# A change to a kernel

A Trainium2 kernel in Tile. Each change is traced through the code before it is run; then its result is given, and at the end why.

## The inputs

From the reference program:

~~~python
D_MODEL = 1024
BATCH = 1
SEQ = 1024
DEPTH = 1
N_META = 16
CHUNK = 64
EPS = 1e-6
HG_HEADS = 4
HG_DIM = 128
HG_WIDTH = HG_HEADS * HG_DIM
GD_HEADS = 4
GD_DK = 128
GD_DV = 128
CONV_W = 4
N_GROUPS = 4
EXPERTS_PER_GROUP = 8
N_EXPERTS = N_GROUPS * EXPERTS_PER_GROUP
TOP_K_FINE = 2
D_FF_EXPERT = 512
MOE_BLOCK = 128
PROJ_SIZES = (HG_WIDTH, HG_WIDTH, HG_WIDTH, HG_WIDTH,
              GD_HEADS * GD_DK, GD_HEADS * GD_DK, GD_HEADS * GD_DV, GD_HEADS * GD_DV,
              GD_HEADS, GD_HEADS, D_MODEL, D_MODEL)
D_PROJ = sum(PROJ_SIZES)
kernel_name = 'hybrid_hgrn2_gdn_hmoe_block'
_drawn_inputs = setup_inputs
def setup_inputs(seed: int = 0) -> dict:
    key = jax.random.key(seed)
    ks = jax.random.split(key, 24)
    f32 = jnp.float32
    nrm = lambda k, shape, scale: jax.random.normal(k, shape, f32) * scale
    dt = jnp.exp(jax.random.uniform(ks[7], (DEPTH, GD_HEADS), f32, math.log(1e-3), math.log(1e-1)))
    return {
        'x': nrm(ks[0], (BATCH, SEQ, D_MODEL), 1.0),
        'meta_tokens': nrm(ks[1], (N_META, D_MODEL), 1.0),
        'hg_lb_logits': nrm(ks[2], (DEPTH + 1, HG_WIDTH), 0.5),
        'norm_mix_g': 1.0 + nrm(ks[3], (DEPTH, D_MODEL), 0.01),
        'w_in': nrm(ks[4], (DEPTH, D_MODEL, D_PROJ), D_MODEL ** -0.5),
        'gd_conv_w': nrm(ks[5], (DEPTH, CONV_W, 2 * GD_HEADS * GD_DK + GD_HEADS * GD_DV), CONV_W ** -0.5),
        'gd_A_log': jnp.log(jax.random.uniform(ks[6], (DEPTH, GD_HEADS), f32, 1.0, 16.0)),
        'gd_dt_bias': dt + jnp.log(-jnp.expm1(-dt)),
        'hg_norm_g': 1.0 + nrm(ks[8], (DEPTH, HG_DIM), 0.01),
        'gd_norm_g': 1.0 + nrm(ks[9], (DEPTH, GD_DV), 0.01),
        'hg_up': nrm(ks[10], (DEPTH, HG_WIDTH, D_MODEL), HG_WIDTH ** -0.5),
        'gd_up': nrm(ks[11], (DEPTH, GD_HEADS * GD_DV, D_MODEL), (GD_HEADS * GD_DV) ** -0.5),
        'w_out': nrm(ks[12], (DEPTH, D_MODEL, D_MODEL), D_MODEL ** -0.5),
        'norm_ffn_g': 1.0 + nrm(ks[13], (DEPTH, D_MODEL), 0.01),
        'router_group_w': nrm(ks[14], (DEPTH, D_MODEL, N_GROUPS), D_MODEL ** -0.5),
        'router_group_b': nrm(ks[15], (DEPTH, N_GROUPS), 0.01),
        'router_expert_w': nrm(ks[16], (DEPTH, D_MODEL, N_EXPERTS), D_MODEL ** -0.5),
        'router_expert_b': nrm(ks[17], (DEPTH, N_EXPERTS), 0.01),
        'w_gate': nrm(ks[18], (DEPTH, N_EXPERTS, D_MODEL, D_FF_EXPERT), D_MODEL ** -0.5),
        'w_up': nrm(ks[19], (DEPTH, N_EXPERTS, D_MODEL, D_FF_EXPERT), D_MODEL ** -0.5),
        'w_down': nrm(ks[20], (DEPTH, N_EXPERTS, D_FF_EXPERT, D_MODEL), D_FF_EXPERT ** -0.5),
        'final_norm_g': 1.0 + nrm(ks[21], (D_MODEL,), 0.01),
    }
def setup_inputs(seed=0):
    import zlib
    import numpy as np
    out = dict(_drawn_inputs(seed))
    spreads = {}
    factors = {'norm_mix_g': 13.736,
     'hg_norm_g': 37.228,
     'gd_norm_g': 31.992,
     'router_group_b': 64.0,
     'router_expert_b': 32.584,
     'final_norm_g': 30.106,
     'norm_ffn_g': 8.0,
     'router_group_w': 3.304,
     'router_expert_w': 3.322,
     'w_gate': 3.111,
     'w_up': 2.895,
     'w_down': 2.9}
    for name, (base, spread) in spreads.items():
        noise = np.random.default_rng([zlib.crc32(name.encode()), seed]).standard_normal(out[name].shape)
        drawn = base * np.exp(spread * noise) if base else spread * noise
        out[name] = jnp.asarray(drawn.astype(out[name].dtype))
    for name, factor in factors.items():
        out[name] = (out[name] * factor).astype(out[name].dtype)
    return out
~~~

## The kernel

This version passes the check below. Parts that the changes do not touch are left out, as marked.

~~~python
import math
from contextlib import ExitStack
import concourse.bass as bass
import concourse.tile as tile
from concourse import mybir
from concourse.masks import make_identity
from concourse._compat import with_exitstack
F32 = mybir.dt.float32
F32R = mybir.dt.float32r
I32 = mybir.dt.int32
I8 = mybir.dt.int8
AF = mybir.ActivationFunctionType
ALU = mybir.AluOpType
AX = mybir.AxisListType
PSUM = bass.MemoryType.PSUM
DRAM = bass.MemoryType.DRAM
P = 128
SEQ = 1024
NM = 16
T = SEQ + NM
D = 1024
KD = D // P
NH = 4
NC = SEQ // P
# ... lines 25 to 27 left out
def block_kernel(ctx, tc, x, meta_tokens, hg_lb_logits, norm_mix_g, w_in, gd_conv_w, gd_A_log, gd_dt_bias,
# ... lines 29 to 33 left out
    V = nc.vector
    x2 = x[0]
    w_in2 = w_in[0]
    const = ctx.enter_context(tc.tile_pool(name="const", bufs=1))
# ... lines 38 to 41 left out
    dr = ctx.enter_context(tc.tile_pool(name="dr", bufs=1, space=DRAM))
# ... lines 43 to 48 left out
    def split(hi, lo, src, eng=V):
        act(out=hi, in_=src, func=AF.Copy)
        return eng.tensor_tensor(out=lo, in0=src, in1=hi.bitcast(F32), op=ALU.subtract)
    def rowbc(ap, n):
        return bass.AP(tensor=ap.tensor, offset=ap.offset, ap=[[0, P], [1, n]])
# ... lines 54 to 65 left out
    mix = ctx.enter_context(tc.tile_pool(name="mix", bufs=1, side="right"))
    wp = ctx.enter_context(tc.tile_pool(name="wp", bufs=2, side="right"))
# ... lines 68 to 71 left out
    with tc.tile_pool(name="vw", bufs=1, side="right") as vw:
        gmix = vw.tile([P, D], F32, name="gmix")
        vws = []
        def vload(j):
            wr = vw.tile([P, KD, 260], F32, name="vwr", tag="vwr", bufs=2)
# ... lines 77 to 79 left out
            wh = vw.tile([P, KD, 260], F32R, name=f"vwh{j}")
            wl = vw.tile([P, KD, 260], F32R, name=f"vwl{j}")
# ... lines 82 to 84 left out
        for c in chunks:
# ... lines 86 to 89 left out
            src = meta_tokens if c == 0 else x2[(c - 1) * P:c * P]
# ... lines 91 to 110 left out
        for c in chunks:
# ... lines 112 to 114 left out
            for j in range(2):
                wh, wl = vws[j]
# ... lines 117 to 131 left out
        V.tensor_scalar(pq, pi, 31, None, op0=ALU.bitwise_and)
# ... lines 133 to 148 left out
        V.tensor_tensor(mf, af, cf, op=ALU.mult)
# ... lines 150 to 161 left out
        V.tensor_scalar(idb, jf, pf, None, op0=ALU.is_equal)
# ... lines 163 to 171 left out
    cols = const.tile([P, 72], F32, name="cols")
# ... lines 173 to 175 left out
    V.tensor_tensor(lmax, l0, l1, op=ALU.max)
# ... lines 177 to 189 left out
    V.tensor_scalar(lbb, lb, 0.5, 0.5, op0=ALU.mult, op1=ALU.add)
    hgg, gdg = cols[:, 56:57], cols[:, 57:58]
# ... lines 192 to 194 left out
    nc.sync.dma_start(out=dtb, in_=rowbc(gd_dt_bias, NH))
    negA = cb.tile([P, NH], F32, name="negA")
    pexp(negA, alog)
# ... lines 198 to 205 stand in the diff
    NT = SEQ // CB
    NB = NBB + NX
    BIG = 1.0e6
    def iota(name, n, base=0, step=1, cm=0):
        a = const.tile([P, n], I32, name=name + "i", tag="iotai")
# ... lines 211 to 215 left out
    io128 = iota("io128", P)
    iox = iota("iox", NX)
    thr = iota("thr", NT, base=CB, step=CB)
# ... lines 219 to 222 left out
    V.tensor_scalar(tri, io128, pid, None, op0=ALU.is_gt)
# ... lines 224 to 229 left out
        return bass.AP(tensor=a.tensor, offset=a.offset, ap=[[P, P], [CS, NC], [1, P]])
    def by_block(a):
        return bass.AP(tensor=a.tensor, offset=a.offset, ap=[[16 * P + 16, 64], [P, 16], [1, 16]])
# ... lines 233 to 236 left out
    h2_dr = dr.tile([SEQ + 1, D], F32, name="h2_dr")
# ... lines 238 to 241 left out
    def proj(col, blocks, evac):
        wr = wp.tile([P, KD, P], F32, name="wr", tag="wr", bufs=2)
        nc.sync.dma_start(out=wr, in_=w_in_v[:, :, col:col + P])
        wh = wp.tile([P, KD, P], F32R, name="wh", tag="wh")
        wl = wp.tile([P, KD, P], F32R, name="wl", tag="wl")
        lo = split(wh, wl, wr)
        for t0, n in blocks:
            ps = pj()
            for k in range(KD):
# ... lines 251 to 253 left out
                last = nc.tensor.matmul(ps[:, :n], wl[:, k], a, start=False, stop=(k == KD - 1))
# ... lines 255 to 264 left out
    def rs_(name, shape, bufs=2):
# ... lines 266 to 270 left out
    def headout(ops, bias, gcol, gate, dst):
# ... lines 272 to 284 left out
        lo, last = yield
# ... lines 286 to 299 left out
    def spill(dst, func, scale=1.0):
# ... lines 301 to 312 left out
    def gdn(h, lo):
# ... lines 314 to 357 left out
        V.tensor_reduce(out=ssk[0:NM, 0:1], in_=sqm, op=ALU.add, axis=AX.X)
# ... lines 359 to 368 left out
        V.tensor_scalar(ssk, ssk, EPS, None, op0=ALU.add)
# ... lines 370 to 394 left out
        nn, at = dg, dt_
        for q in range(4):
            p_ = pr("pkk")
            for c in range(2):
                cc = q * 2 + c
                nc.tensor.matmul(p_[:, c * 256:(c + 1) * 256], kq[:, cc, 0, :],
                                 kq[:, cc].rearrange("p a t -> p (a t)"), start=True, stop=True,
                                 skip_group_check=True)
# ... lines 403 to 413 left out
        V.memset(bass.AP(tensor=xb.tensor, offset=xb.offset, ap=[list(xb.ap[0]), [17, 16]]), 1.0)
# ... lines 415 to 421 left out
        for src, dst in ((xb, xx_dr[j]), (tb, t_dr[j])):
# ... lines 423 to 429 left out
        lo, after = yield
# ... lines 431 to 453 left out
        for m in (32, 64):
            nj = 64 // m
            for q in range(2):
# ... lines 457 to 468 left out
                for c in range(4):
                    for jj in range(nj):
# ... lines 471 to 474 left out
                        if m == 32:
                            nc.tensor.matmul(c3(pt)[r, c, l], xrr, y3[r, c, l], start=True, stop=True,
                                             skip_group_check=True)
# ... lines 478 to 519 left out
    def hgrn(h, lo):
# ... lines 521 to 535 left out
        off = 0
# ... lines 537 to 560 left out
        def blocks(n, of):
            ps = pr("hps")
            for c in range(NC):
                for b in range(4):
                    g = slice(c * P + b * 32, c * P + b * 32 + 32)
                    nc.tensor.matmul(ps[b * 32:b * 32 + 32, c * n:(c + 1) * n], kr[:, g], of(q[:, g]), start=True, stop=True,
                                     skip_group_check=True)
# ... lines 568 to 572 left out
        off = 0
# ... lines 574 to 648 left out
        V.scalar_tensor_tensor(al2, ga, 0.0, negAb, op0=ALU.max, op1=ALU.mult)
# ... lines 650 to 692 left out
        los.append([f() for f in todo[i]])
# ... lines 694 to 704 left out
    first = [0]
# ... lines 706 to 719 left out
    if "oa" in dbg:
        for kind, h in heads:
            nm, t_ = ("ob", ob_dr) if kind == "g" else ("oa", oa_dr)
# ... lines 723 to 726 left out
    hf_dr = dr.tile([SEQ + 1, D], F32, name="hf_dr")
    lg = const.tile([P, NC, 36], F32, name="lg")
    rp = ctx.enter_context(tc.tile_pool(name="rp", bufs=1))
    rawp = ctx.enter_context(tc.tile_pool(name="rawp", bufs=1))
# ... lines 731 to 733 left out
    def r_(name, shape, dt=F32):
        return rp.tile(shape, dt, name=name)
    def bc(a, shape):
        return a.to_broadcast(shape)
    GROUPS = ((0, 4), (4, 7), (7, 8))
    NA = 2 * NC
    ohe = r_("ohe", [P, 2, NC, NE])
    moh = r_("moh", [P, NC, NE], F32R)
# ... lines 742 to 747 stand in the diff
        V.tensor_reduce(out=mx, in_=vals, op=ALU.max, axis=AX.X)
        V.tensor_tensor(hot, vals, bc(mx[:, :, None], [P, HC, n]), op=ALU.is_equal)
        V.scalar_tensor_tensor(hot, hot, -100.0, bc(io128[:, None, 0:n], [P, HC, n]), op0=ALU.mult, op1=ALU.add)
        ix = r_(name + "ix", [P, HC])
        V.tensor_reduce(out=ix, in_=hot, op=ALU.min, axis=AX.X)
        V.tensor_tensor(hot, bc(ix[:, :, None], [P, HC, n]), bc(iom[:, None, 0:n], [P, HC, n]), op=ALU.is_equal)
# ... lines 754 to 773 stand in the diff
        l1 = first_max("s1" + h, sel, NE, ohe[:, 0, cs])
        V.scalar_tensor_tensor(sel, ohe[:, 0, cs], -2.0e30, sel, op0=ALU.mult, op1=ALU.add)
        l2 = first_max("s2" + h, sel, NE, ohe[:, 1, cs])
        V.tensor_tensor(ohb1.rearrange("p (a c) e -> p a c e", a=2)[:, :, cs], ohe[:, :, cs],
                        bc(tok1[:, None, cs, None], [P, 2, HC, NE]), op=ALU.mult)
        last = V.tensor_tensor(moh[:, cs], ohe[:, 0, cs], ohe[:, 1, cs], op=ALU.add)
        with tc.issue_after(last.ins):
            gd = r_("gd" + h, [P, HC, 4])
            V.tensor_tensor(gd, lgh[:, :, 0:4], bc(gmx[:, :, None], [P, HC, 4]), op=ALU.subtract)
            ge = r_("ge" + h, [P, HC, 4])
            pexp(ge.rearrange("p c g -> p (c g)"), gd.rearrange("p c g -> p (c g)"))
            d2 = r_("d2" + h, [P, HC])
# ... lines 786 to 788 left out
    off = r_("off", [P, NC + 1, NE])
    pos = r_("pos", [P, 2, NC])
    ohts = []
    f2 = lambda a: a.rearrange("p a c -> p (a c)")
    def place(c0, c1):
        HC, cs = c1 - c0, slice(c0, c1)
        if c0 == 0:
            ohts.extend(rp.tile([P, NC, P], F32R, name=f"oht{a}", tag=f"ohs{a}") for a in range(2))
        oht = ohts
        prk = pr("prk")
        mohf = moh[:, cs].rearrange("p c e -> p (c e)")
        nc.tensor.matmul(prk[:, 128:128 + HC * NE], ones, mohf, start=True, stop=True, skip_group_check=True)
# ... lines 801 to 806 stand in the diff
        rank = r_("rank" + str(c0), [P, HC, NE])
        V.tensor_tensor(rank, prk[:, 0:HC * NE].rearrange("p (c e) -> p c e", c=HC), off[:, cs], op=ALU.add)
        t4 = rp.tile([P, 2, HC, NE], F32, name="t4", tag="t4")
        V.tensor_tensor(t4, ohe[:, :, cs], bc(rank[:, None], [P, 2, HC, NE]), op=ALU.mult)
        V.tensor_reduce(out=pos[:, :, cs], in_=t4, op=ALU.add, axis=AX.X)
# ... lines 812 to 818 stand in the diff
    nc.sync.dma_start(out=gffn, in_=rowbc(norm_ffn_g, D))
    nc.sync.dma_start(out=hf_dr[0:1], in_=gffn[0:1])
    nc.sync.dma_start(out=h2_dr[0:1], in_=gffn[0:1])
    wrt = tl.tile([P, KD, 36], F32, name="wrt")
    nc.sync.dma_start(out=wrt[:, :, 0:4], in_=router_group_w[0].rearrange("(k p) n -> p k n", p=P))
    nc.sync.dma_start(out=wrt[:, :, 4:36], in_=router_expert_w[0].rearrange("(k p) n -> p k n", p=P))
    V.tensor_tensor(wrt, wrt, cols[:, 64:72, None].to_broadcast([P, KD, 36]), op=ALU.mult)
    brt = tl.tile([P, 36], F32, name="brt")
    nc.sync.dma_start(out=brt[:, 0:4], in_=rowbc(router_group_b, 4))
    nc.sync.dma_start(out=brt[:, 4:36], in_=rowbc(router_expert_b, 32))
    def bo(name, shape):
        return tl.tile(shape, F32R, name=name, tag="bo", bufs=2)
    def w3(load):
        wr = wp.tile([P, 8, P], F32, name="uw", tag="wr", bufs=2)
        load(wr)
        wh = wp.tile([P, 8, P], F32R, name="uwh", tag="wh")
        wl = wp.tile([P, 8, P], F32R, name="uwl", tag="wl")
        split(wh, wl, wr)
        return wh, wl
    def transposed(h2, hT, k0, k1):
        ps = pr("phT")
        for k in range(k0, k1):
            nc.tensor.transpose(out=ps[:, (k - k0) * P:(k - k0 + 1) * P], in_=h2[:, k * P:(k + 1) * P], identity=ident)
        act(out=hT[:, k0:k1], in_=c3(ps)[:, 0:k1 - k0], func=AF.Copy)
    D3 = 3 * D // 4
    def begin(h2):
        hT = wp.tile([P, KD, P], F32, name="hT", tag="wl")
        transposed(h2, hT, 0, 4)
        transposed(h2, hT, 4, 6)
        hf = wp.tile([P, D], F32, name="hff", tag="wh")
        ss = tl.tile([P, 2], F32, name="ss2", tag="ss2", bufs=2)
        act(out=hf[:, 0:D3], in_=h2[:, 0:D3], func=AF.Square, accum_out=ss[:, 0:1])
        V.tensor_scalar(ss[:, 0:1], ss[:, 0:1], 1.0 / D, EPS, op0=ALU.mult, op1=ALU.add)
        return hT, hf, ss
    def finish(cc, h2, hT, hf, ss):
# ... lines 854 to 867 stand in the diff
            nc.gpsimd.tensor_tensor(hf, hf, gffn, op=ALU.mult)
        else:
            V.scalar_tensor_tensor(hf, h2, rs, gffn, op0=ALU.mult, op1=ALU.mult)
        nc.sync.dma_start(out=hf_dr[ts], in_=hf)
        nc.sync.dma_start(out=h2_dr[ts], in_=h2)
    def routed(c0, c1):
        ges.append(choose(c0, c1))
        place(c0, c1)
    for hv in range(2):
        hs = slice(hv * H, (hv + 1) * H)
        if hv == 0:
            old = [rp.tile([P, 2, H], F32, name=f"old{a}", tag=f"ohs{a}") for a in range(2)]
        oh = rawp.tile([P, 8, H], F32R, name="oh", tag="oh")
        tgs = rawp.tile([P, 4, H], F32, name="tgs", tag="tg")
        ol = bo("ol", [P, 8, H])
        for k in range(8):
            t_ = wp.tile([P, H], F32, name="old", tag="st", bufs=3) if hv else old[k % 2][:, k // 2 % 2]
            nc.sync.dma_start(out=t_, in_=(oa_dr if k < 4 else ob_dr)[k % 4][:, hs])
            split(oh[:, k], ol[:, k], t_)
        mm = [mix.tile([P, 8, H], F32R, name=f"mm{g}", tag=f"xh{g}") for g in range(2)]
        for n in range(8):
# ... lines 889 to 892 left out
            wh, wl = w3(ldu)
# ... lines 894 to 914 left out
        for q in range(4):
            wo = bo("wo", [P, 2, 8, 256])
            for g in range(2):
                wr = wp.tile([P, 8, P], F32, name="wor", tag="wr", bufs=2)
                cs = slice(q * 256 + g * P, q * 256 + (g + 1) * P)
                nc.sync.dma_start(out=wr, in_=wo_v[:, :, cs])
                split(wo[:, 0, :, g * P:(g + 1) * P], wo[:, 1, :, g * P:(g + 1) * P], wr)
            qs = slice(q * 256, (q + 1) * 256)
            for c in range(4):
                ts = slice(c * P, (c + 1) * P)
# ... lines 925 to 932 left out
                if q == 3:
                    if c > 0:
                        finish(*pend)
                    if hv and c == 3:
                        ges.append(choose(*GROUPS[1]))
                    pend = (hv * 4 + c, h2s[c]) + begun
# ... lines 939 to 964 stand in the diff
    ohx = r_("ohx", [P, NE])
    nohx = r_("nohx", [P, NE])
    ktmp = r_("ktmp", [P, NE])
    kcol = r_("kcol", [P, 1])
    def pick(after):
        with tc.issue_after(after.ins):
            V.tensor_scalar(key[:, ND:], keys[:, ND:], float(-NE), None, op0=ALU.add)
            V.scalar_tensor_tensor(key[:, 0:ND], off[:, NC, 0:ND], float(NE), keys[:, 0:ND], op0=ALU.mult, op1=ALU.add)
            V.tensor_tensor(ktmp, key, ident[:, 0:NE], op=ALU.mult)
            V.tensor_reduce(out=kcol, in_=ktmp, op=ALU.add, axis=AX.X)
            V.tensor_scalar(ktmp, key, kcol, None, op0=ALU.is_gt)
            V.tensor_reduce(out=rank, in_=ktmp, op=ALU.add, axis=AX.X)
            V.tensor_scalar(perm, io128[0:NE, 0:NE], rank[0:NE], None, op0=ALU.is_equal)
            ps = pr("prk2")
            nc.tensor.matmul(ps[0:1, 0:NE], pid[0:NE], perm, start=True, stop=True, skip_group_check=True)
            V.tensor_copy(pei, ps[0:1, 0:NE])
            V.tensor_copy(pef, ps[0:1, 0:NE])
# ... lines 982 to 1002 stand in the diff
        with tc.issue_after(after.ins):
            for (c0, c1), ge in zip(GROUPS, ges):
                cs = slice(c0, c1)
                gs = r_("gs" + str(c0), [P, c1 - c0])
                V.tensor_reduce(out=gs, in_=ge, op=ALU.add, axis=AX.X)
                V.scalar_tensor_tensor(gs, wts[:, 1, cs], 1.0, gs, op0=ALU.add, op1=ALU.mult)
                V.reciprocal(wts[:, 0, cs], gs)
                V.tensor_tensor(wts[:, 1, cs], wts[:, 1, cs], wts[:, 0, cs], op=ALU.mult)
            V.tensor_copy(wtp[:, 0], wtf)
            V.tensor_tensor(wtp[:, 1], wtf, wtp[:, 0].bitcast(F32), op=ALU.subtract)
# ... lines 1013 to 1023 stand in the diff
        V.tensor_scalar(kcol, rank, float(ND) - 0.5, float(CB - CL), op0=ALU.is_lt, op1=ALU.mult)
        V.scalar_tensor_tensor(kcol, rank, float(NF) - 0.5, kcol, op0=ALU.is_gt, op1=ALU.mult)
        dsh = r_("dsh", [NE, NE], F32R)
        V.tensor_scalar(dsh, ident[0:NE, 0:NE], kcol[0:NE], None, op0=ALU.mult)
        psh = pr("psh")
# ... lines 1029 to 1041 stand in the diff
        V.tensor_reduce(out=nx, in_=gtx, op=ALU.add, axis=AX.X)
        zne = ktmp
        V.tensor_tensor(zne, nx, ohx, op=ALU.mult)
        xb = r_("xb", [P, 1])
        V.tensor_reduce(out=xb, in_=zne, op=ALU.add, axis=AX.X)
        V.tensor_scalar(xb, xb, 1.0, None, op0=ALU.max)
        V.tensor_tensor(nx, nx, zne, op=ALU.subtract)
        V.memset(zne, 0.0)
        xend = r_("xend", [P, NE])
        V.tensor_tensor_scan(xend, nx, zne, 0.0, op0=ALU.add, op1=ALU.add)
        V.tensor_scalar(xend, xend, xb, None, op0=ALU.add)
        xst = r_("xst", [P, NE])
        V.tensor_tensor(xst, xend, nx, op=ALU.subtract)
        V.tensor_tensor(xst, xst, nohx, op=ALU.mult)
        exs = r_("exs", [P, 2, NC])
        for a in range(2):
            t8 = rp.tile([P, NC, NE], F32, name="t8", tag="t4")
            V.tensor_tensor(t8, ohe[:, a], bc(xst[:, None, :], [P, NC, NE]), op=ALU.mult)
# ... lines 1060 to 1063 left out
        V.tensor_reduce(out=pb, in_=gt2, op=ALU.add, axis=AX.X)
        slot = r_("slot", [P, NA])
        V.scalar_tensor_tensor(slot, pb, -float(CB), posf, op0=ALU.mult, op1=ALU.add)
        blk = r_("blk", [P, NA])
        V.tensor_tensor(blk, pb, f2(exs), op=ALU.add)
        V.scalar_tensor_tensor(blk, pb, 0.0, blk, op0=ALU.is_gt, op1=ALU.mult)
# ... lines 1070 to 1075 left out
        V.tensor_tensor(ohc[:, :, 0:NX].rearrange("p (a c) b -> p a c b", a=2), ohb.rearrange("p (a c) b -> p a c b", a=2),
                        bc(tok1[:, None, :, None], [P, 2, NC, NX]), op=ALU.mult)
        for a in range(2):
            V.tensor_tensor(ohc[:, :, (a + 1) * NX:(a + 2) * NX], ohb, bc(wtp[:, a, :, None].bitcast(F32), [P, NA, NX]), op=ALU.mult)
        po = spread(oht, ohc, 3 * NX)
        rows(po[:, 0:NX], S1)
        V.tensor_copy(wsl[:, S1], po[:, NX:2 * NX])
        V.tensor_tensor(wsl[:, S1], wsl[:, S1], po[:, 2 * NX:], op=ALU.add)
        gt3 = rp.tile([1, NX, NE], F32, name="gt3", tag="ohb1")
        V.tensor_tensor(gt3, bc(xend[0:1, None, :], [1, NX, NE]), bc(iox[0:1, :, None], [1, NX, NE]), op=ALU.is_le)
        xe = r_("xe", [1, NX])
        V.tensor_reduce(out=xe, in_=gt3, op=ALU.add, axis=AX.X)
# ... lines 1088 to 1090 left out
        V.tensor_scalar(xei, xe, float(NE - 1), None, op0=ALU.min)
        V.tensor_scalar(nxi[:, 0:1], xend[0:1, NE - 1:NE], -1.0, 0.0, op0=ALU.add, op1=ALU.max)
        V.tensor_scalar(nxi[:, 1:2], xend[0:1, NE - 1:NE], 1.0, None, op0=ALU.is_gt)
    wg_e = w_gate[0].rearrange("e (p k) f -> e p (k f)", p=P)
# ... lines 1095 to 1104 stand in the diff
        nc.gpsimd.memset(xg, 0.0)
    raws = []
# ... lines 1107 to 1116 stand in the diff
    hxp = c3(hxp)
    hT = mo.tile([P, 2, 4, CB], F32R, name="hT")
    turn = {"h": 0, "l": 0, "x": 0, "p": 0, "y": 0}
    def next_(key, n):
        turn[key] += 1
# ... lines 1122 to 1127 stand in the diff
        ring.append(ring.pop(0))
# ... lines 1129 to 1150 stand in the diff
        xgv = xg.rearrange("t (p k) -> t k p", k=KD)
        for g in range(2):
            ps = pr("pxg")
            for k in range(4):
                nc.tensor.transpose(out=ps[:, k * P:k * P + CB], in_=xgv[:CB, g * 4 + k],
                                    identity=ident[:CB, :CB])
            last = split(xTh[:, g * 4:g * 4 + 4], xTl[:, g * 4:g * 4 + 4], c3(ps)[:, :, :CB])
        return xTh, xTl, last
    def stage_gu(xTs, load):
        pgu = []
        for j, src in enumerate((wg_e, wu_e)):
            pss = [pr("pgu") if i and j else psp.tile([P, 512], F32, name="pgu", tag="pj") for i in range(len(xTs))]
            for q in range(2):
                wq = wload(load, src, q)
                for k in range(4):
                    kk = q * 4 + k
                    wh, wl = wq[k // 2]
                    s = slice((k % 2) * 512, (k % 2 + 1) * 512)
                    for ps, (xTh, xTl, _) in zip(pss, xTs):
                        nc.tensor.matmul(ps[:CB], xTh[:, kk], wh[:, s], start=(kk == 0), stop=False)
                        nc.tensor.matmul(ps[:CB], xTl[:, kk], wh[:, s], start=False, stop=False)
                        nc.tensor.matmul(ps[:CB], xTh[:, kk], wl[:, s], start=False, stop=(kk == 7))
            pgu.append(pss)
        hhs = []
        for i, (pg, pu) in enumerate(zip(*pgu)):
            act(out=sg[:CB], in_=pg[:CB], func=AF.Silu)
            hh = rp.tile([P, 512], F32, name="mhh1", tag="ohb1") if i else hh0
            V.tensor_tensor(hh[:CB], sg[:CB], pu[:CB], op=ALU.mult)
            hhs.append(hh)
        return hhs
    def stage_h(hhs):
        r = []
        for i, hh in enumerate(hhs):
            hv = hh.rearrange("t (p k) -> t k p", k=4)
            ps = pr("phh")
            for k in range(4):
                nc.tensor.transpose(out=ps[:, k * P:k * P + CB], in_=hv[:CB, k], identity=ident[:CB, :CB])
            if i:
                hx = rp.tile([P, 2, 4, CB], F32R, name="hx", tag="ohs1")
            else:
                hx = hT
            hTh, hTl = hx[:, 0], hx[:, 1]
            split(hTh, hTl, c3(ps)[:, :, :CB])
            r.append((hTh, hTl))
        return r
    def stage2(cols, load, hTs):
        pys = [[pr("pyd")[:CB] for _ in range(2)] for _ in hTs]
        for q in range(2):
            wq = wload(load, wd_e, q)
            for k in range(2):
                kk = q * 2 + k
                wh, wl = wq[k]
                for py, (hTh, hTl) in zip(pys, hTs):
                    for g in range(2):
                        s = slice(g * 512, (g + 1) * 512)
                        nc.tensor.matmul(py[g], hTh[:, kk], wh[:, s], start=(kk == 0), stop=False)
                        nc.tensor.matmul(py[g], hTl[:, kk], wh[:, s], start=False, stop=False)
                        nc.tensor.matmul(py[g], hTh[:, kk], wl[:, s], start=False, stop=(kk == 3))
        for py, (ridx, wcol) in zip(pys, cols or ()):
            yt = yts[next_("y", 2)]
            for g in range(2):
# ... lines 1212 to 1218 stand in the diff
        for g in range(2):
            ps = pr("pxg")
            for k in range(4):
                nc.tensor.transpose(out=ps[:, k * P:(k + 1) * P], in_=xgv[:, g * 4 + k], identity=ident)
            if g:
                V.tensor_copy(xT[:, 4:8], c3(ps))
            else:
                act(out=xT[:, 0:4], in_=c3(ps), func=AF.Copy)
        return xT
    def pair_mm(ps, lhsT, ws, s, start, stop):
        for hs, w in zip(HALVES, ws):
            nc.tensor.matmul(ps[hs], lhsT[:, hs], w[2][:, s], start=start, stop=stop, skip_group_check=True)
    def pair_gu(xT, loads):
        pgu = []
# ... lines 1233 to 1239 stand in the diff
            pgu.append(ps)
        act(out=sg, in_=pgu[0], func=AF.Silu)
        V.tensor_tensor(hh0, sg, pgu[1], op=ALU.mult)
# ... lines 1243 to 1245 left out
        ps = pr("phh")
        for k in range(4):
            nc.tensor.transpose(out=ps[:, k * P:(k + 1) * P], in_=hv[:, k], identity=ident)
        act(out=hxp, in_=c3(ps), func=AF.Copy)
        return hxp
# ... lines 1251 to 1257 stand in the diff
                    pair_mm(py[g], hx[:, kk], ws, slice(k * 1024 + g * 512, k * 1024 + (g + 1) * 512), kk == 0, kk == 3)
        if cols is not None:
# ... lines 1260 to 1271 stand in the diff
            nc.sync.dma_start(out=wr, in_=src[e][:, o:o + w])
        return ld
    def by_index(ix):
        er = nc.values_load(ix, engines=[mybir.EngineType.SP], min_val=0, max_val=NE - 1)
# ... lines 1276 to 1282 stand in the diff
        a, b = (NF * c // (NPR - 1) for c in (c, c + 1))
        steps += [(NF + c,)] + full[a:b]
# ... lines 1285 to 1297 stand in the diff
            if i == XG:
# ... lines 1299 to 1319 stand in the diff
            down(*pend)
# ... lines 1321 to 1348 stand in the diff
    V.tensor_copy(rowf, lridx)
    rowc = mo.tile([P, NC], F32, name="rowc")
    V.tensor_scalar(rowc, chunk0, rowf, -1.0, op0=ALU.subtract, op1=ALU.mult)
    def h2load(c):
        nc.sync.dma_start(out=accs[c][0], in_=h2_dr[1 + c * P:1 + (c + 1) * P])
    def normout(c):
# ... lines 1355 to 1360 left out
        last = V.scalar_tensor_tensor(acc[1][:, 0:FS], acc[0][:, 0:FS], rs, gfin[:, 0:FS], op0=ALU.mult, op1=ALU.mult)
# ... lines 1362 to 1364 left out
        return last
    (pyl,) = down(pend[0], None, *pend[2:])
    yh, yl = whs[next_("h", len(whs))], wls[next_("l", len(wls))]
    ohl = whs[next_("h", len(whs))].rearrange("p (c t) -> p c t", c=NC)
    V.tensor_tensor(ohl, bc(io128[:, None, :], [P, NC, P]), bc(rowc[:, :, None], [P, NC, P]), op=ALU.is_equal)
    for c in range(NC):
        h2load(c)
    for g in range(2):
        s = slice(g * 512, (g + 1) * 512)
        act(out=yh[:LN, s], in_=pyl[g][:LN], func=AF.Copy, scale=lwcol[:LN])
        V.scalar_tensor_tensor(yl[:LN, s], pyl[g][:LN], lwcol[:LN], yh[:LN, s].bitcast(F32), op0=ALU.mult, op1=ALU.subtract)
    for c in range(NC):
        for g in range(2):
            s = slice(g * 512, (g + 1) * 512)
            ps = pr("pfin")
            nc.tensor.matmul(ps, ohl[:LN, c], yh[:LN, s], start=True, stop=False)
            nc.tensor.matmul(ps, ohl[:LN, c], yl[:LN, s], start=False, stop=True)
            V.tensor_tensor(accs[c][0][:, s], accs[c][0][:, s], ps, op=ALU.add)
        last = normout(c)
# ... lines 1384 to 1393 stand in the diff
            V.tensor_copy(gi[:, 0:1], tabi[:, bass.ds(i + NBB + 1, 1)])
            wc = mo.tile([P, 1], F32, name="ovw")
            V.tensor_copy(wc, wsl[:, bass.ds(i + NBB + 1, 1)])
# ... lines 1397 to 1404 stand in the diff
_INS = ['x', 'meta_tokens', 'hg_lb_logits', 'norm_mix_g', 'w_in', 'gd_conv_w', 'gd_A_log', 'gd_dt_bias',
        'hg_norm_g', 'gd_norm_g', 'hg_up', 'gd_up', 'w_out', 'norm_ffn_g', 'router_group_w', 'router_group_b',
        'router_expert_w', 'router_expert_b', 'w_gate', 'w_up', 'w_down', 'final_norm_g']
_OUTS = [((1, 1024, 1024), 'float32')]
def kernel(**inputs):
# ... lines 1410 to 1414 left out
    for name in _INS:
        a = _np.ascontiguousarray(inputs[name])
        arrays[f"in_{name}_dram"] = a
        args.append(nc.dram_tensor(f"in_{name}_dram", a.shape, mybir.dt.from_np(a.dtype), kind="ExternalInput").ap())
    for i, (shape, dtype) in enumerate(_OUTS):
        dt = mybir.dt.from_np(_np.dtype(dtype))
        args.append(nc.dram_tensor(f"out_{i}_dram", shape, dt, kind="ExternalOutput").ap())
# ... lines 1422 to 1426 left out
~~~

## The check

Each version is built for the chip and then run in the instruction-level simulator with its race detector on. The run must end, and the outputs must be finite and agree with the reference within bounds. A version can fail by a data race, a semaphore race, a deadlock, NaN or inf, wrong values, a read of memory that it has not written, or a refusal by the build. The simulator fills memory that was never written with NaN and refuses most reads of bytes that still belong to an earlier tile. Tile gives a tile its slot at its first write; tiles of one tag take their slots in the order in which the code first writes them, while other ready work may be reordered; a deadlock over slots is found when the kernel is built.

## Change 1, to the kernel above

~~~diff
--- before.py
+++ after.py
@@ -198,8 +198,8 @@
     V.tensor_scalar(negA, negA, -1.0, None, op0=ALU.mult)
     NE, NX, CB = 32, 24, 112
     CL = P // 2
-    ND = NE - 3
-    NF = 11
+    ND = NE - 2
+    NF = 12
     NPR = (ND - NF) // 2
     NW = NF + NPR
     NBB = NW + NE - ND
@@ -742,6 +742,8 @@
     wts = r_("wts", [P, 2, NC])
     iom = r_("iom", [P, NE])
     V.tensor_scalar(iom, io128[:, 0:NE], -100.0, None, op0=ALU.add)
+    mbig = r_("mbig", [P, 4])
+    V.memset(mbig, -1.0e30)
     def first_max(name, vals, n, hot):
         HC = vals.shape[1]
         mx = r_(name + "mx", [P, HC])
@@ -754,20 +756,19 @@
         return mx
     ohb1 = rp.tile([P, NA, NE], F32R, name="ohb1", tag="ohb1")
     ohef = ohe.rearrange("p a c e -> p (a c) e")
-    def spread(oh, dst, n, ps=None, groups=GROUPS):
+    def spread(oh, dst, n, ps=None, groups=GROUPS, first=True, last=True):
         ps = pr("ptb") if ps is None else ps
-        for g in groups:
-            for a in range(2):
-                for c in range(*g):
-                    nc.tensor.matmul(ps[:, 0:n], oh[a][:, c], dst[:, a * NC + c],
-                                     start=(a == 0 and c == 0), stop=(a == 1 and c == NC - 1))
+        ac = [(a, c) for g in groups for a in range(2) for c in range(*g)]
+        for i, (a, c) in enumerate(ac):
+            nc.tensor.matmul(ps[:, 0:n], oh[a][:, c], dst[:, a * NC + c], start=first and i == 0,
+                             stop=last and i == len(ac) - 1)
         return ps[:, 0:n]
     def choose(c0, c1):
         h, HC, cs = str(c0), c1 - c0, slice(c0, c1)
         lgh = lg[:, cs]
         goh = r_("goh" + h, [P, HC, 4])
         gmx = first_max("g" + h, lgh[:, :, 0:4], 4, goh)
-        V.tensor_scalar(goh, goh, 1.0e30, -1.0e30, op0=ALU.mult, op1=ALU.add)
+        V.scalar_tensor_tensor(goh, goh, 1.0e30, bc(mbig[:, None, :], [P, HC, 4]), op0=ALU.mult, op1=ALU.add)
         sel = rp.tile([P, HC, NE], F32, name="sel", tag="sel")
         V.tensor_tensor(sel.rearrange("p c (g e) -> p c g e", g=4), lgh[:, :, 4:36].rearrange("p c (g e) -> p c g e", g=4),
                         bc(goh[:, :, :, None], [P, HC, 4, 8]), op=ALU.add)
@@ -801,6 +802,7 @@
         nc.tensor.matmul(prk[:, 0:HC * NE], tri, mohf, start=True, stop=True, skip_group_check=True)
         if c0 == 0:
             V.memset(off[:, 0], 0.0)
+            V.memset(off[:, 0, ND:ND + 1], float(CL))
         for c in range(HC):
             V.tensor_tensor(off[:, c0 + c + 1], off[:, c0 + c], prk[:, 128 + c * NE:128 + (c + 1) * NE],
                             op=ALU.add)
@@ -812,7 +814,25 @@
         for a in range(2):
             for c in range(c0, c1):
                 V.tensor_scalar(oht[a][:, c], io128, pos[:, a, c:c + 1], None, op0=ALU.is_equal)
+    n0 = r_("n0", [P, 2])
+    tabi = r_("tabi", [P, NB], I32)
+    tabB = r_("tabB", [P, NBB - NF], I32)
+    V.tensor_scalar(tabB, io128[:, 0:NBB - NF], 0.0, BIG, op0=ALU.mult, op1=ALU.add)
+    wsl = r_("wsl", [P, NB])
+    emp = r_("emp", [P, NB])
+    tab1 = r_("tab1", [P, NE])
+    tabf = r_("tabf", [P, 1])
+    def rows(ps, s):
+        V.tensor_scalar(emp[:, s], ps, 0.0, None, op0=ALU.is_equal)
+        return V.scalar_tensor_tensor(tabi[:, s], emp[:, s], BIG, ps, op0=ALU.mult, op1=ALU.add)
+    def second(a, b):
+        return V.tensor_copy(tabB[CL:P, a - NF:b - NF], tabi[CL:P, a:b])
+    def fixed_rows(t, c):
+        for hs, e in zip(HALVES, (ND + 1, ND)):
+            V.tensor_copy(tabf[hs], t[hs, e:e + 1])
+        return rows(tabf, slice(c, c + 1))
     H = SEQ // 2
+    HALVES = slice(0, CL), slice(CL, P)
     ges = []
     tl = ctx.enter_context(tc.tile_pool(name="tl", bufs=1, side="right"))
     gffn = tl.tile([P, D], F32, name="gffn", tag="gffn")
@@ -854,14 +874,16 @@
         ts = slice(cc * P + 1, (cc + 1) * P + 1)
         pl = pr("plg")
         for k in range(6):
-            nc.tensor.matmul(pl[:, 0:36], hT[:, k], wrt[:, k], start=(k == 0), stop=False)
+            for hs in HALVES:
+                nc.tensor.matmul(pl[hs, 0:36], hT[:, k, hs], wrt[:, k], start=(k == 0), stop=False, skip_group_check=True)
         act(out=hf[:, D3:], in_=h2[:, D3:], func=AF.Square, accum_out=ss[:, 1:2])
         V.tensor_scalar(ss[:, 1:2], ss[:, 1:2], 1.0 / D, ss[:, 0:1], op0=ALU.mult, op1=ALU.add)
         rs = tl.tile([P, 1], F32, name="rs2", tag="rs2", bufs=2)
         nc.gpsimd.tensor_tensor(rs, ss[:, 1:2], mhalf, op=ALU.pow)
         transposed(h2, hT, 6, 8)
         for k in range(6, 8):
-            nc.tensor.matmul(pl[:, 0:36], hT[:, k], wrt[:, k], start=False, stop=(k == 7))
+            for hs in HALVES:
+                nc.tensor.matmul(pl[hs, 0:36], hT[:, k, hs], wrt[:, k], start=False, stop=(k == 7), skip_group_check=True)
         V.scalar_tensor_tensor(lg[:, cc], pl[:, 0:36], rs, brt, op0=ALU.mult, op1=ALU.add)
         if cc == NC - 1:
             act(out=hf, in_=h2, func=AF.Copy, scale=rs)
@@ -939,26 +961,24 @@
         finish(*pend)
         if hv == 0:
             routed(*GROUPS[0])
+            oht = ohts
+            V.tensor_copy(n0, off[:, 4, ND:])
+            V.tensor_copy(off[:, 4, ND:], off[:, 0, ND:])
+            ptb = spread(oht, ohb1, NE, groups=GROUPS[:1])
+            V.tensor_copy(tab1, ptb)
+            fixed_rows(tab1, NW)
+            second(NW, NW + 1)
     place(*GROUPS[1])
     ptb = pr("ptb")
-    oht = ohts
-    spread(oht, ohb1, NE, ptb, GROUPS[:2])
+    spread(oht, ohb1, NE, ptb, GROUPS[1:2], last=False)
     routed(*GROUPS[2])
-    spread(oht, ohb1, NE, ptb, GROUPS[2:])
-    tabi = r_("tabi", [P, NB], I32)
-    wsl = r_("wsl", [P, NB])
-    emp = r_("emp", [P, NB])
-    def rows(ps, s):
-        V.tensor_scalar(emp[:, s], ps, 0.0, None, op0=ALU.is_equal)
-        return V.scalar_tensor_tensor(tabi[:, s], emp[:, s], BIG, ps, op0=ALU.mult, op1=ALU.add)
+    spread(oht, ohb1, NE, ptb, GROUPS[2:], first=False)
     wtf, posf = f2(wts), f2(pos)
     S1 = slice(NBB, NB)
-    tabbed = rows(ptb[:, ND:NE], slice(NW, NBB))
-    tab1 = r_("tab1", [P, NE])
-    V.tensor_copy(tab1, ptb[:, 0:NE])
+    tabbed = fixed_rows(ptb, NW + 1)
+    V.tensor_tensor(tab1, tab1, ptb[:, 0:NE], op=ALU.add)
     pei = r_("pei", [1, NE], I32)
     pef = r_("pef", [1, NE])
-    rowb = r_("rowb", [CL, NPR], I32)
     perm = r_("perm", [NE, NE])
     rank = r_("rankc", [P, 1])
     key = r_("key", [P, NE])
@@ -982,21 +1002,18 @@
             V.tensor_reduce(out=kcol, in_=key, op=ALU.max, axis=AX.X)
             V.tensor_scalar(ohx, key, kcol, None, op0=ALU.is_equal)
             V.tensor_scalar(nohx, ohx, -1.0, 1.0, op0=ALU.mult, op1=ALU.add)
-            t = ranked(tab1)
-            rows(t[:, 0:NW], slice(0, NW))
-            V.tensor_scalar(ktmp[0:CL, 0:NPR], t[0:CL, NW:], 0.0, None, op0=ALU.is_equal)
-            return V.scalar_tensor_tensor(rowb, ktmp[0:CL, 0:NPR], BIG, t[0:CL, NW:], op0=ALU.mult, op1=ALU.add)
+            rows(ranked(tab1), slice(0, NW))
+            return second(NF, NBB)
     def ranked(t):
         ps = pr("prt")
         nc.tensor.transpose(out=ps[0:NE, 0:P], in_=t, identity=ident)
         tT = rp.tile([NE, P], F32, name="tT", tag="sel")
         V.tensor_copy(tT, ps[0:NE, 0:P])
-        o = ps[:, 256:256 + NW + NPR]
+        o = ps[:, 256:256 + NW]
         nc.tensor.matmul(o[:, 0:NF], tT, perm[:, 0:NF], start=True, stop=True, skip_group_check=True)
         for b in range(2):
             nc.tensor.matmul(o[b * CL:(b + 1) * CL, NF:NW], tT[:, 0:CL], perm[:, NF + b * NPR:NF + (b + 1) * NPR],
                              start=True, stop=True, skip_group_check=True)
-        nc.tensor.matmul(o[0:CL, NW:], tT[:, 0:CL], perm[:, NF + NPR:ND], start=True, stop=True, skip_group_check=True)
         return o
     wtp = r_("wtp", [P, 2, NA], F32R)
     def weigh(after):
@@ -1013,11 +1030,15 @@
             ohw = rp.tile([P, NA, 2, NE], F32R, name="ohw", tag="ohb1")
             for a in range(2):
                 V.tensor_tensor(ohw[:, :, a], ohef, bc(wtp[:, a, :, None].bitcast(F32), [P, NA, NE]), op=ALU.mult)
-            pw = spread(oht, ohw.rearrange("p a b e -> p a (b e)"), 2 * NE)
-            V.tensor_copy(tab1, pw[:, 0:NE])
-            V.tensor_tensor(tab1, tab1, pw[:, NE:], op=ALU.add)
-            V.tensor_copy(wsl[:, NW:NBB], tab1[:, ND:NE])
-            V.tensor_copy(wsl[:, 0:NW], ranked(tab1)[:, 0:NW])
+            for i, g in enumerate((GROUPS[:1], GROUPS[1:])):
+                pw = spread(oht, ohw.rearrange("p a b e -> p a (b e)"), 2 * NE, groups=g)
+                t = ktmp if i else tab1
+                V.tensor_copy(t, pw[:, 0:NE])
+                V.tensor_tensor(t, t, pw[:, NE:], op=ALU.add)
+                for hs, e in zip(HALVES, (ND + 1, ND)):
+                    V.tensor_copy(wsl[hs, NW + i:NW + i + 1], t[hs, e:e + 1])
+            V.tensor_tensor(tab1, tab1, ktmp, op=ALU.add)
+            V.tensor_copy(wsl[:, 0:NW], ranked(tab1))
     xei = r_("xei", [1, NX], I32)
     nxi = r_("nxi", [1, 2], I32)
     def overflow():
@@ -1029,13 +1050,25 @@
         nc.tensor.matmul(psh[:, 0:NE], ones[0:NE], dsh, start=True, stop=True)
         shf = r_("shf", [P, NE])
         V.tensor_copy(shf, psh[:, 0:NE])
+        V.memset(shf[:, ND:ND + 1], float(CB - P))
+        V.memset(shf[:, ND + 1:], float(CB - CL))
         V.tensor_tensor(off[:, NC], off[:, NC], shf, op=ALU.add)
+        V.tensor_tensor(n0, n0, shf[:, ND:], op=ALU.add)
+        V.tensor_scalar(n0, n0, -float(CB), 0.0, op0=ALU.add, op1=ALU.max)
+        V.tensor_scalar(off[:, NC, ND:], off[:, NC, ND:], float(CB), None, op0=ALU.max)
+        V.tensor_tensor(off[:, NC, ND:], off[:, NC, ND:], n0, op=ALU.add)
         psx = r_("psx", [P, 2, NC])
         for a in range(2):
             t8 = rp.tile([P, NC, NE], F32, name="t8", tag="t4")
             V.tensor_tensor(t8, ohe[:, a], bc(shf[:, None, :], [P, NC, NE]), op=ALU.mult)
             V.tensor_reduce(out=psx[:, a], in_=t8, op=ALU.add, axis=AX.X)
         V.tensor_tensor(pos, pos, psx, op=ALU.add)
+        for a in range(2):
+            t8 = rp.tile([P, 4, 2], F32, name="t8", tag="t4")
+            V.tensor_tensor(t8, ohe[:, a, 4:, ND:], bc(n0[:, None, :], [P, 4, 2]), op=ALU.mult)
+            V.tensor_reduce(out=psx[:, a, 4:], in_=t8, op=ALU.add, axis=AX.X)
+        V.scalar_tensor_tensor(psx[:, :, 4:], pos[:, :, 4:], float(CB), psx[:, :, 4:], op0=ALU.is_ge, op1=ALU.mult)
+        V.tensor_tensor(pos[:, :, 4:], pos[:, :, 4:], psx[:, :, 4:], op=ALU.add)
         gtx = r_("gtx", [P, NE, NT])
         V.tensor_tensor(gtx, bc(off[:, NC, :, None], [P, NE, NT]), bc(thr[:, None, :], [P, NE, NT]), op=ALU.is_gt)
         nx = r_("nx", [P, NE])
@@ -1095,10 +1128,10 @@
     wu_e = w_up[0].rearrange("e (p k) f -> e p (k f)", p=P)
     wd_e = w_down[0].rearrange("e (p k) f -> e p (k f)", p=P)
     mo = ctx.enter_context(tc.tile_pool(name="mo", bufs=1))
-    XB, RMIN, NFETCH = 2, 4, 6 * NE
+    XB, RMIN, NFETCH, NR = 2, 4, 6 * NE, 12
     XG = 6
     LA = 1
-    nraw, nuse, early = [0], [0], []
+    nraw, kept = [0], {}
     h4 = [tl.tile([P, D], F32, name=f"h4{i}", tag="h2", bufs=4) for i in range(4)]
     xgs, yts = h4[:XB], h4[XB:]
     for xg in xgs:
@@ -1107,10 +1140,14 @@
     for pool, tag, n, b in ((mix, "xl", 4, 1), (rawp, "tg", 1, 1), (rawp, "oh", 2, 1), (tl, "bo", 2, 2), (mix, "xh0", 2, 1)):
         t_ = pool.tile([P, n, 2048], F32, name="raw" + tag, tag=tag, bufs=b)
         raws += [[t_[:, i, 0:1024], t_[:, i, 1024:], t_[:, i]] for i in range(n)]
-    sx = mix.tile([P, 4, 1024], F32R, name="sx", tag="xh1")
-    whs = [sx[:, i] for i in range(2)] + [wp.tile([P, 1024], F32R, name=f"mwh{i}", tag="wh") for i in range(2)]
-    wls = [sx[:, i + 2] for i in range(2)] + [wp.tile([P, 1024], F32R, name=f"mwl{i}", tag="wl") for i in range(2)]
-    wls.append(tl.tile([P, 1024], F32R, name="mwl4", tag="gffn"))
+    t_ = mix.tile([P, 2048], F32, name="rawxx", tag="xh1")
+    raws.append([t_[:, 0:1024], t_[:, 1024:], t_])
+    whs, wls = [], []
+    def split_tiles():
+        sx = mix.tile([P, 4, 1024], F32R, name="sx", tag="xh1")
+        whs.extend([sx[:, i] for i in range(2)] + [wp.tile([P, 1024], F32R, name=f"mwh{i}", tag="wh") for i in range(2)])
+        wls.extend([sx[:, i + 2] for i in range(2)] + [wp.tile([P, 1024], F32R, name=f"mwl{i}", tag="wl") for i in range(2)])
+        wls.append(tl.tile([P, 1024], F32R, name="mwl4", tag="gffn"))
     xTs = tl.tile([P, 2, 2, KD, CB], F32R, name="xTs", tag="bo", bufs=2)
     xTp = [wp.tile([P, KD, P], F32, name=f"xTp{i}", tag="wr", bufs=2) for i in range(2)]
     sg, hh0, hxp = (wp.tile([P, 512], F32, name="msg" + str(i), tag="st", bufs=3) for i in range(3))
@@ -1122,6 +1159,8 @@
         return (turn[key] - 1) % n
     ring = list(range(len(raws)))
     def fetch(load, src, q):
+        if nraw[0] == NR:
+            ring.remove(NR - 1)
         if nraw[0] >= NFETCH - 12 and nraw[0] % 3 == 0 and len(ring) > RMIN:
             ring.pop(0)
         wr = raws[ring[0]]
@@ -1129,22 +1168,20 @@
         nraw[0] += 1
         load(wr[2], src, q * 2048, 2048)
         return wr
-    def raw(load, src, q):
-        nuse[0] += 1
-        return early.pop(0) if early else fetch(load, src, q)
     def wload(load, src, q):
-        wr = raw(load, src, q)
+        wr = fetch(load, src, q)
+        if not whs:
+            split_tiles()
         r = []
         for g in range(2):
             wh, wl = whs[next_("h", len(whs))], wls[next_("l", len(wls))]
-            with tc.issue_after(tabbed.ins) if nuse[0] <= 6 else ExitStack():
-                split(wh, wl, wr[g])
+            split(wh, wl, wr[g])
             r.append((wh, wl))
         return r
-    def gather(xg, gidx, n=CB):
-        nc.gpsimd.indirect_dma_start(out=xg[:n], out_offset=None, in_=hf_dr,
+    def gather(xg, gidx, n=CB, m=SEQ):
+        nc.gpsimd.indirect_dma_start(out=xg[:n], out_offset=None, in_=hf_dr[0:m + 1],
                                      in_offset=bass.IndirectOffsetOnAxis(ap=gidx[:n], axis=0),
-                                     bounds_check=SEQ, oob_is_err=False)
+                                     bounds_check=m, oob_is_err=False)
     def stage_x(xg):
         i = next_("x", 2)
         xTh, xTl = xTs[:, i, 0], xTs[:, i, 1]
@@ -1212,7 +1249,6 @@
                 act(out=yt[:CB, g * 512:(g + 1) * 512], in_=py[g], func=AF.Copy, scale=wcol[:CB])
             scatter(yt, ridx)
         return pys
-    HALVES = slice(0, CL), slice(CL, P)
     def pair_x(xg):
         xT = xTp[next_("p", 2)]
         xgv = xg.rearrange("t (p k) -> t k p", k=KD)
@@ -1233,7 +1269,7 @@
         for src in (wg_e, wu_e):
             ps = psp.tile([P, 512], F32, name="pgu", tag="pj")
             for q in range(2):
-                ws = [raw(load, src, q) for load in loads]
+                ws = loads(src, q)
                 for k in range(4):
                     kk = q * 4 + k
                     pair_mm(ps, xT[:, kk], ws, slice(k * 512, (k + 1) * 512), kk == 0, kk == 7)
@@ -1251,7 +1287,7 @@
     def pair_down(cols, loads, hx):
         py = [pr("pyd") for _ in range(2)]
         for q in range(2):
-            ws = [raw(load, wd_e, q) for load in loads]
+            ws = loads(wd_e, q)
             for k in range(2):
                 kk = q * 2 + k
                 for g in range(2):
@@ -1260,12 +1296,12 @@
             yt = yts[next_("y", 2)]
             act(out=yt[:, 0:512], in_=py[0], func=AF.Copy, scale=cols[0][1])
             V.tensor_scalar(yt[:, 512:], py[1], cols[0][1], None, op0=ALU.mult)
-            scatter(yt, cols[0][0], P)
+            scatter(yt, cols[0][0])
         return [py]
-    def scatter(yt, ridx, n=CB):
-        for r, ix in [(slice(0, n), ridx)] if n == CB else zip(HALVES, ridx):
-            nc.gpsimd.indirect_dma_start(out=h2_dr, out_offset=bass.IndirectOffsetOnAxis(ap=ix[0:r.stop - r.start], axis=0),
-                                         in_=yt[r], in_offset=None, bounds_check=SEQ, oob_is_err=False,
+    def scatter(yt, ridx):
+        for ix, n in ridx:
+            nc.gpsimd.indirect_dma_start(out=h2_dr, out_offset=bass.IndirectOffsetOnAxis(ap=ix[0:n], axis=0),
+                                         in_=yt[0:n], in_offset=None, bounds_check=SEQ, oob_is_err=False,
                                          compute_op=ALU.add)
     def by_expert(e):
         def ld(wr, src, o, w):
@@ -1276,7 +1312,7 @@
         def ld(wr, src, o, w):
             nc.sync.dma_start(out=wr, in_=src[bass.ds(er, 1)][0][:, o:o + w])
         return ld
-    steps = [(c,) for c in range(NBB - 1, NW - 1, -1)]
+    steps = [(NW,), (NW + 1,)]
     full = [(c, NBB) if c == 0 else (c,) for c in range(NF)]
     full = full[2:8] + full[0:2] + full[8:]
     for c in range(NPR):
@@ -1285,13 +1321,22 @@
     gq = [(n, c) for n, cs in enumerate(steps) for c in cs]
     got = []
     def paired(n):
-        return NF <= steps[n][0] < NW
+        return steps[n][0] >= NF
     def weights(n):
         c = steps[n][0]
         if c >= NW:
-            return by_expert(c - NW + ND)
+            loads = [by_expert(NE - 1), by_expert(ND)]
+            def both(src, q):
+                k = (src.tensor.name, q)
+                if k not in kept:
+                    kept[k] = [fetch(load, src, q) for load in loads]
+                return kept[k]
+            return both
         ix = lambda r: by_index(pei[:, r:r + 1])
-        return [ix(c), ix(c + NPR)] if paired(n) else ix(c)
+        if paired(n):
+            loads = [ix(c), ix(c + NPR)]
+            return lambda src, q: [fetch(load, src, q) for load in loads]
+        return ix(c)
     def ahead(m):
         while len(got) < len(gq) and gq[len(got)][0] <= m:
             i, (n, c) = len(got), gq[len(got)]
@@ -1299,21 +1344,19 @@
                 xgs.append(rp.tile([P, D], F32, name="xg2", tag="ohs0"))
                 nc.gpsimd.memset(xgs[2], 0.0)
             xg = xgs[i % 2] if i < XG else xgs[(i - XG + 2) % 3]
-            gather(xg, tabi[:, c:c + 1], P if paired(n) else CB)
+            gather(xg, tabi[:, c:c + 1], P if paired(n) else CB, H if c == NW else SEQ)
             got.append(xg)
     def gathered(n):
         ahead(n)
         if paired(n):
             return pair_x(*[got[i] for i in range(len(gq)) if gq[i][0] == n])
         return [stage_x(got[i]) for i in range(len(gq)) if gq[i][0] == n]
-    for e, srcs in ((0, (wg_e, wu_e)), (1, (wg_e, wu_e)), (0, (wd_e,)), (2, (wg_e, wu_e))):
-        early += [(weights(e), src, q) for src in srcs for q in range(2)]
-    early = [fetch(*a) for a in early[:len(raws)]]
+    def places(c, n):
+        return [(tabi[:, c:c + 1], CL), (tabB[:, c - NF:c - NF + 1], P)] if paired(n) else [(tabi[:, c:c + 1], CB)]
     def down(n, *a):
         return (pair_down if paired(n) else stage2)(*a)
     pend = None
     xT = gathered(0)
-    first = xT[0][2]
     for n in range(len(steps)):
         load = weights(n)
         if n == len(steps) - 1:
@@ -1321,28 +1364,27 @@
             pend = None
         hh = (pair_gu if paired(n) else stage_gu)(xT, load)
         if n == 0:
-            picked = pick(first)
+            picked = pick(tabbed)
+            weigh(picked)
         if n + 1 < len(steps):
             xT = gathered(n + 1)
             ahead(n + 1 + (LA if n >= XG else 0))
         if pend is not None:
             down(*pend)
-        cols_ = [(tabi[:, c:c + 1], wsl[:, c:c + 1]) for c in steps[n]]
-        if paired(n):
-            c = steps[n][0]
-            cols_ = [((tabi[:, c:c + 1], rowb[:, c - NF:c - NF + 1]), wsl[:, c:c + 1])]
+        cols_ = [(places(c, n), wsl[:, c:c + 1]) for c in steps[n]]
         pend = (n, cols_, load, (pair_h if paired(n) else stage_h)(hh))
         if n == 0:
-            weigh(picked)
+            down(*pend)
+            pend = None
         if n == 3:
             with tc.issue_after(picked.ins):
                 overflow()
     FS = 768
     gfin = xgs[1]
     nc.sync.dma_start(out=gfin, in_=rowbc(final_norm_g[None, :], D))
-    idle = [i for i in range(len(raws)) if i not in ring] + ring
+    idle = [i for i in range(NR - 1) if i not in ring] + ring
     accs = [raws[i] for i in idle[:NC]]
-    lridxs, lwcol = pend[1][0]
+    lplaces, lwcol = pend[1][0]
     LN = P if paired(len(steps) - 1) else CB
     lridx = tabi[:, steps[-1][0]:steps[-1][0] + 1]
     rowf = mo.tile([P, 1], F32, name="rowf")
@@ -1384,10 +1426,10 @@
     nxo = mo.tile([1, 1], I32, name="nxo")
     with tc.issue_after(last.ins):
         V.tensor_copy(nxo, nxi[:, 1:2])
+    oreg = nc.values_load(nxo, min_val=0, max_val=1)
+    with tc.For_i(0, oreg, 1) as j:
         ylast = xgs[2]
         V.tensor_tensor(ylast[:LN], yh[:LN].bitcast(F32), yl[:LN].bitcast(F32), op=ALU.add)
-    oreg = nc.values_load(nxo, min_val=0, max_val=1)
-    with tc.For_i(0, oreg, 1) as j:
         nreg = nc.values_load(nxi[0:1, 0:1], min_val=0, max_val=NX - 1)
         with tc.For_i(0, nreg, 1) as i:
             gi = mo.tile([P, 1], I32, name="ovi")
@@ -1397,8 +1439,8 @@
             V.memset(xgs[0], 0.0)
             load = by_index(xei[:, bass.ds(i + 1, 1)])
             gather(xgs[0], gi[:, 0:1])
-            stage2([(gi[:, 0:1], wc)], load, stage_h(stage_gu([stage_x(xgs[0])], load)))
-        scatter(ylast, lridxs, LN)
+            stage2([([(gi[:, 0:1], CB)], wc)], load, stage_h(stage_gu([stage_x(xgs[0])], load)))
+        scatter(ylast, lplaces)
         for c in range(NC):
             h2load(c)
             normout(c)
~~~

### Trace

1. Hunks in order.
   - Constants: ND 29→30, NF 11→12. NPR=(30-12)//2=9, NW=21, NBB=21+2=23, NB=47.
   - `mbig` [P,4] added; `spread` gets `first`/`last`; `choose` uses `mbig`.
   - `off[:, 0, ND]` starts at 64.
   - `n0`, `tabB` [P,11], `tabf`, `rows`, `second`, `fixed_rows` and `HALVES` are new or moved.
   - `finish`: router matmuls split into two partition halves of `pl`.
   - After `routed(*GROUPS[0])`: `n0` saved, `off[:, 4, ND:]` reset, first table made.
   - `ptb` covers groups 1 and 2; `rowb` goes; `ranked` is narrower.
   - `weigh` runs two spreads; `overflow` corrects the fixed experts.
   - Raw buffers: a 12th in tag `xh1`; `early` goes; `kept` and lazy `split_tiles` come.
   - `gather` gets bound `m`; `scatter` takes (index, count) pairs.
   - Step list, `weights`, `places`, `down` at n==0, tail `idle`, and `ylast` inside the `For_i`.

2. `mbig`: memset to -1e30 before any `choose`. `goh*1e30 + mbig` gives 0 or -1e30. `goh` is [P,HC,4] and the broadcast is [P,HC,4]. Closed.

3. `finish`: does the second half's `start` at k=0 clear the first half's bits? The outputs are `pl[0:64]` and `pl[64:128]`. The Trainium skill's PSUM page says a first matmul clears the bank only over the quadrants it writes, here 0-1 and 2-3. Each half has its own k=0 start, then k=1..7 accumulate. lhsT is [128,64], wrt [128,36]. All 128 rows read by VectorE are written.

4. Ranks of the fixed experts. Trip c=0 starts at off = 64 for expert 30 and 0 for expert 31. `place(0,4)` writes off[1..4] and reads off[0:4] for rank. Then `n0` = (64+c1, c1) and off[4, ND:] returns to (64, 0). `place(4,7)` starts from off[4], after that reset in program order on the same tile, so Tile orders them. Other experts keep running counts.

5. First table: `spread(..., groups=GROUPS[:1])` runs 8 matmuls; i=0 starts and i=7 stops. `fixed_rows` takes rows 0..63 from column 31 and rows 64..127 from column 30. Expert 30's first rank is 64, so its first 64 tokens are in rows 64..127; expert 31's are in rows 0..63. `HALVES` is bound before the first call. `rows(tabf, 21:22)` writes all 128 rows; `second(21, 22)` writes `tabB[64:128, 9]`. The rest of `tabB` was filled with BIG, so no unwritten byte is read.

6. Second table: groups 1 and 2 are one accumulation. Group 1 starts at i=0 with `last=False` and group 2 has `first=False` and stops at its end. No second start hits that bank in between unless `pr` reuses it, and `ptb` is live until its readers. `tab1` = first + second sums disjoint positions for experts 0..29. In columns 30 and 31 it mixes token ids. Do these reach an index? `key[:, ND:]` is lowered by 32, so these rank 30 and 31, while `ranked` uses perm columns 0:12, 12:21 and 21:30. Never selected.

7. `ranked`: o is 21 wide. Columns 0..11 are written on 128 rows; columns 12..20 on rows 0:64 and 64:128. Full coverage for `rows(ranked(tab1), 0:21)`. `second(12, 23)` then copies 11 columns into `tabB` 0..10, the whole width, and column 22 was written by `fixed_rows(ptb, 22)`.

8. Weights: `weigh(picked)` is traced at n==0 before `down(*pend)`. It writes wsl[:,21] from the first half and wsl[:,22] from the rest, each in two partition halves, then 0..20. It reads `oht` before `overflow` at n==3 rebuilds from it. `ges` holds three entries by then. The `issue_after` edges run from earlier VectorE instructions to later ones, so no cycle shows.

9. Step order: 21, 22, 12, 2, 13, 3, 4, 14, 5, 15, 6, 7, 16, (0,23), 17, 1, 8, 18, 9, 19, 10, 11, 20. The slices a:b = 12c//8..12(c+1)//8 cover all 12 full steps and c=8 gives none, so the last is 20, paired, LN=128. Gather index 6 (`xg2` in tag `ohs0`) is made at n=5, after `overflow` at n=3. Column 23 is used at n=13.

10. Raw ring, 12 entries: 4+1+2+2+2+1. At n=0 gate takes 0..3, up 4..7, down 8..11, kept by (name, q). At n=1 nothing is fetched. At n=2 the test nraw==12 removes entry 11, and gate and up fill 0..7. Is a kept down buffer overwritten before step 1's down? Step 1's down is traced in iteration 2 after those eight fetches and reads 8..11, untouched. Step 2's down comes in iteration 3, after four stage_gu fetches into 8, 9, 10, 0. Do those overwrite a raw still wanted? Entries 8..10 were last read by step 1's down and 0 by step 2's gate. Closed.

11. `sx` in tag `xh1` waits for `mm1`, then `rawxx`. Its first write comes in the first `wload` at n=3, while `rawxx` is last read in iteration 2 and `idle` uses `range(NR - 1)`. No wait runs backwards. Sizes: rawxx 8 KiB, sx 16 KiB, mm1 16 KiB: the slot does not grow. The new small tiles add little.

12. Fetch total of the steps: 12 + 12·6 + 9·12 = 192 = NFETCH. In the steps pops fall at 180, 183, 186 and 189: ring 11→7. `idle` has 4+7=11 entries and 8 are taken, from tiles already written.

13. Pair halves: loads are [expert 31, expert 30], and `pair_mm` gives rows 0:64 the first. That agrees with `fixed_rows`. Paired ranks 12..20 pair with 21..29.

14. Gather of column 21: source rows 0..512, bound 512. First-half token values are 1..512 and empties are BIG. Skipped rows keep the memset zeros. Scatter: (tabi, 64), then (tabB, 128) with rows 0..63 BIG. A token in both experts is in two DMAs. The skill's DMA page warns of duplicates inside one DMA and of accumulates in flight together; each DMA's valid indices are unique, and Tile orders the two writes to `h2_dr`.

15. Overflow: shf is -16 and 48, so both fixed experts reach pos 112 at local rank 64. n0 = max(48+c1-112,0) = max(c1-64,0). off = max(48+c2,112)+n0. Example c1=70, c2=66: n0=6, off=120; first-half pos 112..117, second-half 112,113 raised to 118,119. With c1=c2=30: off=112, and `is_gt` 112 is false, no block. psx[:, :, 4:] is rewritten on both a before the read. Exact.

16. Tail: `ylast` is now computed inside the j loop, before the inner loop's `wload` overwrites `yh`/`yl`; the trip count is at most 1. `lplaces` is the pair list and `scatter` accepts it; `stage2` in the loop gets `[(gi, CB)]`.

17. Weighing: no fault was found. The riskiest access is reuse of the kept down buffers 8..11, closed by `down(*pend)` in iteration 2 preceding the ninth new fetch. What remains is SBUF room and omitted lines. The forecast is a pass.

Verdict before the run: it passes the check (chance of passing: 85 in 100).

### Result

The version passed the check.

## Why change 1 passed

A near version deadlocked:

~~~text
DeadlockException: Deadlock detected!
Tile xg2_10806 (needed by I-10807, InstMemset from kernel.py::1345) is waiting for a slot of tag 'ohs0' of pool 'rp' (bufs=1); all of that tag's slots are held by oht0_8799.
Tile sx_10351 (needed by I-10357, InstActivation from kernel.py::50) is waiting for a slot of tag 'xh1' of pool 'mix' (bufs=1); all of that tag's slots are held by rawxx_9972.
If the tiles on a line above must be live at the same time, raise bufs= for their tag or give some of them another tag.
  line 1464, in kernel: with tile.TileContext(nc) as tc:
~~~

From that version to this one:

~~~diff
--- before.py
+++ after.py
@@ -1383,5 +1383,5 @@
     gfin = xgs[1]
     nc.sync.dma_start(out=gfin, in_=rowbc(final_norm_g[None, :], D))
-    idle = [i for i in range(len(raws)) if i not in ring] + ring
+    idle = [i for i in range(NR - 1) if i not in ring] + ring
     accs = [raws[i] for i in idle[:NC]]
     lplaces, lwcol = pend[1][0]
~~~

It holds because `idle` leaves out raw buffer 11. That buffer is `rawxx`, in tag `xh1` of pool `mix`, whose single slot `sx` takes next. `fetch` executes `ring.remove(NR - 1)` at `nraw[0] == NR`, so buffer 11 is last read by step 1's `down(*pend)`, traced in iteration 2. The first `wload` comes in iteration 3, where `split_tiles` creates `sx`.

In the near version `range(len(raws))` is `range(12)`. Buffer 11 is not in `ring`, so it joins the three entries popped by then, all below 11. It stands fourth in `idle` and falls inside `idle[:NC]` with `NC` 8. `accs` then hands it to `h2load` and `normout` after the step loop. `rawxx` must live until the tail, while the splits before that tail need `sx` in its slot. The message says so: `sx_10351` waits for `xh1`, held by `rawxx_9972`. The line for `xg2_10806` and `oht0_8799` is likely a consequence: work blocked behind `sx` keeps `oht0` from being released.

The deciding rule comes from the message: with `bufs=1`, a tile gets the slot only once its holder is released. `range(NR - 1)` gives 3 + 8 = 11 candidates, none of them `rawxx`.

The trace in hindsight. The forecast was right. Step 11 decided it: it ties `rawxx`'s last read in iteration 2 to `sx`'s first write at n=3 and to `range(NR - 1)`. Step 12 gives the 11 entries of `idle`, but its split 4+7 is false. Recounted: 12 + 72 + 108 = 192 fetches and four pops in the steps, yet `idle` is computed before the last `down`, which makes the final four of these fetches. At that point 188 fetches have been made and three pops (180, 183, 186), so `ring` has 8 entries and `idle` has 3+8. The pop at 189 comes later. The slip changes neither the total of 11 nor the forecast. Step 17 named buffers 8..11 as riskiest; the near run shows the tail's claim on buffer 11 was a real edge too. Step 6 rests on the left-out definition of `keys`, step 8 on left-out lines for what `overflow` does to `oht`. The pass settles the space doubt and the slot order for the build, and the simulator's values on this input; it settles nothing about the chip.

To carry over. When a buffer list includes a tile whose one-slot tag is later given to another tile, check every later selection from that list, including the tail's reuse after the loop, for the retired index.
